# A change to a kernel

A Trainium2 kernel in Tile for eight cores. Each change is traced through the code before it is run; then its result is given, and at the end why.

## The inputs

From the reference program:

~~~python
D_MODEL = 2048
BATCH = 1
SEQ = 256
DEPTH = 1
CHUNK = 64
M_WIDTH = D_MODEL // 2
R_WIDTH = D_MODEL - M_WIDTH
M_HEADS = 4
M_HEAD_DIM = M_WIDTH // M_HEADS
R_BLOCKS = 8
R_BLOCK_DIM = R_WIDTH // R_BLOCKS
CONV_WIDTH = 4
LRU_C = 8.0
N_GROUPS = 4
EXPERTS_PER_GROUP = 8
N_EXPERTS = N_GROUPS * EXPERTS_PER_GROUP
TOP_K = 2
D_EXPERT = D_MODEL // 4
MOE_BLOCK = 128
EPS = 1e-6
IN_SPLITS = [M_WIDTH, M_WIDTH, M_WIDTH, M_WIDTH, M_HEADS, M_HEADS, R_WIDTH, R_WIDTH]
IN_WIDTH = sum(IN_SPLITS)
kernel_name = 'hybrid_mlstm_rglru_hmoe_block'
_first_inputs = setup_float32
_narrow_inputs = setup_float32
~~~

The reference program's inputs, by name, type and shape, before any split over the cores:

~~~text
x: bfloat16 [1, 256, 2048]
c: bfloat16 [1, 2048]
w_ada: bfloat16 [1, 2048, 12288]
b_ada: bfloat16 [1, 12288]
w_in: bfloat16 [1, 2048, 6152]
b_gates: bfloat16 [1, 8]
conv_qk: bfloat16 [1, 4, 2048]
mh_norm_g: bfloat16 [1, 1024]
lru_conv_w: bfloat16 [1, 4, 1024]
lru_conv_b: bfloat16 [1, 1024]
w_lru_a: bfloat16 [1, 8, 128, 128]
b_lru_a: bfloat16 [1, 1024]
w_lru_x: bfloat16 [1, 8, 128, 128]
b_lru_x: bfloat16 [1, 1024]
lru_lambda: bfloat16 [1, 1024]
lru_norm_g: bfloat16 [1, 1024]
w_out: bfloat16 [1, 2048, 2048]
w_group: bfloat16 [1, 2048, 4]
b_group: bfloat16 [1, 4]
w_router: bfloat16 [1, 2048, 32]
b_router: bfloat16 [1, 32]
w_e_gate: bfloat16 [1, 32, 2048, 512]
w_e_up: bfloat16 [1, 32, 2048, 512]
w_e_down: bfloat16 [1, 32, 512, 2048]
final_g: bfloat16 [2048]
~~~

## The kernel

This version passes the check below. Parts that the changes do not touch are left out, as marked.

~~~python
import numpy as np
from contextlib import ExitStack
from concourse import bass, mybir
BF = mybir.dt.bfloat16
F32 = mybir.dt.float32
I32 = mybir.dt.int32
OP = mybir.AluOpType
AF = mybir.ActivationFunctionType
AX = mybir.AxisListType
A4 = ("core_a", "core_b")
A8 = ("core_a", "core_b", "hbm")
ALL = [list(range(8))]
EPS = 1e-6
LN64 = 4.1588830833596715
def input_shard_spec():
    return {
        "mh_norm_g": (None, A4),
        "lru_conv_w": (None, None, A4),
        "lru_conv_b": (None, A4),
        "b_lru_a": (None, A4),
        "b_lru_x": (None, A4),
        "lru_lambda": (None, A4),
# ... lines 23 to 30 left out
def kernel(tc, ins, outs):
    nc = tc.nc
    V, S, G, T, Y = nc.vector, nc.scalar, nc.gpsimd, nc.tensor, nc.sync
    NU = 5
    NF = 12
# ... lines 36 to 47 left out
    pid = nc.partition_id()
    h4 = pid // 2
    par = pid % 2
    with tc.sbuf_pool(name="cst", bufs=1) as cst, tc.sbuf_pool(name="wring", bufs=11) as wring, \
            tc.sbuf_pool(name="big", bufs=3) as big, tc.sbuf_pool(name="sm", bufs=2) as sm, \
            tc.psum_pool(name="pa", bufs=4) as pa, tc.psum_pool(name="pb", bufs=4) as pb:
        def bank(pool=pb):
            return pool.tile([128, 512], F32, name="bank")
        def wtile():
            return wring.tile([128, 4096], BF, name="w")
        def bigt(dt=BF):
            return big.tile([128, 4096], BF, name="bigt")
        ag1 = cst.tile([128, 8, 4], F32, name="ag1")
        agh = cst.tile([128, 8, 42], F32, name="agh")
        yall = cst.tile([128, 8, 2, 256], BF, name="yall")
        x1all = cst.tile([128, 8, 2, 256], BF, name="x1all")
        lgall = cst.tile([128, 8, 2, 37], F32, name="lgall")
        rs = yall
        fin = x1all
        fss = cst.tile([128, 8, 2], F32, name="fss")
        stream = []
        def dep(inst, other, sync=False):
            tc.add_manual_dep(inst.ins, other.ins.name, mybir.DependencyInfo(mybir.DependencyClass.Sync if sync else mybir.DependencyClass.NoSync, mybir.DependencyReason.DATA), reason="order")
        def bulk1(out, in_, **kw):
            d = Y.dma_start(out=out, in_=in_, **kw)
            if len(stream) >= 4:
                dep(d, stream[-4], True)
            stream.append(d)
        def bulk(out, in_, split, n=4, **kw):
            for q in range(n):
                if split == 1 and out.shape[1] == 2 and n == 4:
                    o, i = out[:, q // 2, (q % 2) * 1024:(q % 2 + 1) * 1024], in_[:, q // 2, (q % 2) * 1024:(q % 2 + 1) * 1024]
                else:
                    w = out.shape[1] // n
                    o, i = out[:, q * w:(q + 1) * w], in_[:, q * w:(q + 1) * w]
                bulk1(o, i, **kw)
        def table(name, after):
            p = S.preload_act_table_set(name)
            if after is not None:
                dep(p, after)
            return p
        cT = cst.tile([128, 16], BF, name="cT")
        Y.dma_start(out=cT[:], in_=ins["c"][0].rearrange("(p a) -> p a", a=16))
        brow2 = cst.tile([2, 256], BF, name="brow2")
        prow = cst.tile([14, 256], BF, name="prow")
        cq = ins["conv_qk"][0].rearrange("j (g c) -> j g c", g=2)
        Y.dma_start(out=prow[0:4, :], in_=cq[:, 0, bass.ds(h4 * 256, 256)])
        x_sb = big.tile([128, 2, 2048], BF, name="bigt")
        xv = ins["x"][0].rearrange("(t p) c -> p t c", p=128)
        Y.dma_start(out=x_sb[:, 0], in_=xv[:, 0])
        Y.dma_start(out=x_sb[:, 1], in_=xv[:, 1])
        idf = cst.tile([128, 128], F32, name="idf")
        G.memset(idf[:], 0.0)
        G.affine_select(out=idf[:], in_=idf[:], compare_op=OP.not_equal, fill=1.0, base=0, pattern=[[-1, 128]], channel_multiplier=1)
        brow = cst.tile([6, 256], BF, name="brow")
        G.dma_start(out=brow[:], in_=ins["b_ada"][0].rearrange("(s r c) -> s r c", s=6, r=8)[:, bass.ds(pid, 1), :].rearrange("s r c -> s (r c)"))
        G.dma_start(out=brow2[:], in_=ins["b_ada"][0].rearrange("(s h r c) -> s h r c", s=6, h=4, r=2)[5, bass.ds(h4, 1)].rearrange("h r c -> (h r) c"))
        G.dma_start(out=prow[4:8, :], in_=cq[:, 1, bass.ds(h4 * 256, 256)])
        for i, n in enumerate(["mh_norm_g", "lru_conv_b", "b_lru_a", "b_lru_x", "lru_lambda", "lru_norm_g"]):
            G.dma_start(out=prow[8 + i:9 + i, :], in_=ins[n][:])
        G.dma_start(out=prow[0:4, :], in_=ins["lru_conv_w"][0], cond=par > 0)
        wav = ins["w_ada"][0].rearrange("(p a) (s r c) -> p a s r c", p=128, s=6, r=8)
        wada = {}
        def load_ada(s):
            t = wtile()
            v = t[:].rearrange("p (a c) -> p a c", c=256)
            bulk(v, wav[:, :, s, bass.ds(pid, 1), :].rearrange("p a r c -> p a (r c)"), 8)
            wada[s] = v
        load_ada(1)
        load_ada(0)
        wr = cst.tile([128, 2, 36], BF, name="wr")
        bg = cst.tile([1, 8], BF, name="bg")
        brt = cst.tile([1, 36], BF, name="brt")
        fgb = cst.tile([128, 256], BF, name="fgb")
        wlr = cst.tile([128, 2, 2, 128], BF, name="wlr")
        oh = cst.tile([128, 192], F32, name="oh")
        xsh = cst.tile([128, 2, 256], BF, name="xsh")
        wiv = ins["w_in"][0].rearrange("(a p) c -> p a c", p=128)
        c0 = par * 4104
        def load_in(c, cond=None, n=4):
            t = wtile()
            v = t[:].rearrange("p (a c) -> p a c", c=256)
            kw = dict(n=n) if cond is None else dict(cond=cond, n=n)
            bulk(v, wiv[:, :, bass.ds(c, 256)], 8, **kw)
            return v
        evn = par < 1
        wA = load_in(h4 * 256 + c0)
        wB = load_in(h4 * 256 + c0 + 1024)
        wg = cst.tile([128, 16, 8], BF, name="wg")
        Y.dma_start(out=wg[:], in_=wiv[:, :, 4096:4104])
        G.dma_start(out=oh[:], in_=sel_tab[bass.ds(pid, 1), :].rearrange("o c -> (o c)").partition_broadcast(128))
        G.dma_start(out=bg[:], in_=ins["b_gates"][:])
        Y.dma_start(out=wlr[:, 0], in_=ins["w_lru_a"][0].rearrange("n c d -> c n d"), cond=par > 0)
        Y.dma_start(out=wlr[:, 1], in_=ins["w_lru_x"][0].rearrange("n c d -> c n d"), cond=par > 0)
        wC = load_in(h4 * 256 + 2048, evn, 2)
        wD = load_in(h4 * 256 + 3072, evn, 2)
        for q, w in enumerate((wC, wD)):
            bulk(w, wav[:, :, 5, bass.ds(h4 * 2 + q, 1), :].rearrange("p a r c -> p a (r c)"), 8, n=1, cond=par > 0)
        Y.dma_start(out=xsh[:], in_=xv[:, :, bass.ds(pid * 256, 256)])
        G.dma_start(out=wr[:, :, 0:4], in_=ins["w_group"][0].rearrange("(i p) c -> p i c", p=128))
        G.dma_start(out=wr[:, :, 4:36], in_=ins["w_router"][0].rearrange("(i p) c -> p i c", p=128))
        G.dma_start(out=brt[:, 0:4], in_=ins["b_group"][:])
        G.dma_start(out=brt[:, 4:36], in_=ins["b_router"][:])
        load_ada(3)
        load_ada(4)
        load_ada(2)
        wo_t = wtile()
        wo = wo_t[:].rearrange("p (a c) -> p a c", c=256)
        bulk(wo, ins["w_out"][0].rearrange("(a p) c -> p a c", p=128), 8)
        Y.dma_start(out=fgb[:], in_=ins["final_g"][:].partition_broadcast(128))
        def load_whole(e, cond=None):
            kw = {} if cond is None else dict(cond=cond)
            tl = []
            for k, n_ in enumerate(("w_e_gate", "w_e_up", "w_e_down")):
                src = ins[n_][0][bass.ds(e, 1)].rearrange("r a b -> (r a) b").rearrange("(a p) f -> p a f", p=128)
                n = 8 if k < 2 else 2
                for q in range(2):
                    t = wtile()
                    v = t[:].rearrange("p (a f) -> p a f", a=n)
                    bulk(v, src[:, q * n:(q + 1) * n, :], n // 2, **kw)
                    tl.append(v)
            return tl
        def load_half(e, cond=None, pieces=4):
            kw = dict(n=pieces) if cond is None else dict(cond=cond, n=pieces)
            tl = []
            for k, n_ in enumerate(("w_e_gate", "w_e_up", "w_e_down")):
                src = ins[n_][0][bass.ds(e, 1)].rearrange("r a b -> (r a) b")
                t = wtile()
                if k < 2:
                    v = t[:].rearrange("p (a f) -> p a f", f=256)
                    bulk(v, src.rearrange("(a p) f -> p a f", p=128)[:, :, bass.ds(par * 256, 256)], 8, **kw)
                else:
                    v = t[:].rearrange("p (a f) -> p a f", f=2048)
                    bulk(v, src.rearrange("(h a p) f -> p h a f", p=128, a=2)[:, bass.ds(par, 1)].rearrange("p h a f -> p (h a) f"), 1, **kw)
                tl.append(v)
            return tl
        wex0 = load_whole(pid)
        wex1 = load_half(h4 + 8)
        idb = cst.tile([128, 128], BF, name="idb")
        V.tensor_copy(idb[:], idf[:])
        onef = cst.tile([128, 128], F32, name="onef")
        V.memset(onef[:], 1.0)
        zrow = cst.tile([1, 128], BF, name="zrow")
        V.memset(zrow[:], 0.0)
        oneb = cst.tile([128, 256], BF, name="oneb")
        V.memset(oneb[:], 1.0)
        e6 = cst.tile([6, 6, 2], BF, name="e6")
        V.memset(e6[:], 0.0)
        V.tensor_copy(e6[:, :, 0], idf[0:6, 0:6])
        upf = cst.tile([128, 128], F32, name="upf")
        G.affine_select(out=upf[:], in_=onef[:], compare_op=OP.is_ge, fill=0.0, base=0, pattern=[[1, 128]], channel_multiplier=-1)
        sub = cst.tile([128, 128], BF, name="sub")
        G.affine_select(out=sub[:], in_=oneb[:, 0:128], compare_op=OP.is_gt, fill=0.0, base=0, pattern=[[1, 128]], channel_multiplier=-1)
        neg = cst.tile([128, 128], F32, name="neg")
        V.tensor_scalar(neg[:], upf[:], -1e30, 1e30, OP.mult, OP.add)
        iot = cst.tile([128, 256], BF, name="iot")
        G.iota(iot[:], pattern=[[1, 256]], base=1, channel_multiplier=0, allow_small_or_imprecise_dtypes=True)
        epst = cst.tile([128, 3], F32, name="epst")
# ... lines 206 to 209 left out
        def rsq(out, ssum, scale, tb=None):
            i = S.activation(out, ssum, AF.Ln, bias=eps, scale=scale)
            if tb is not None:
                dep(i, tb)
            return S.activation(out, out, AF.Exp, scale=-0.5)
        with tc.collective(replica_groups=ALL, sems=11, shared_outs=[ag1[:], agh[:], yall[:], x1all[:], lgall[:], fss[:]]) as cc:
            ct = sm.tile([128, 16], F32, name="ct")
# ... lines 217 to 220 left out
            cs = sm.tile([128, 16], F32, name="cs")
            V.tensor_tensor(cs[:], ct[:], cT[:], OP.mult)
            chl = cst.tile([128, 16, 2], BF, name="chl")
            V.tensor_copy(chl[:, :, 0], cs[:])
            V.tensor_tensor(chl[:, :, 1], cs[:], chl[:, :, 0], OP.subtract)
            mod = cst.tile([128, 6, 2], F32, name="mod")
            def adaln(segs, after=None):
                p = bank()
                pv = p[:, 0:24].rearrange("p (s i k) -> p s i k", s=6, i=2)
                for s in segs:
                    for i in range(2):
                        m = T.matmul(pv[:, s, i, :], brow[:, i * 128:(i + 1) * 128], e6[:, s, :], start=True, stop=False)
                        if after is not None:
                            dep(m, after)
                        for a in range(16):
                            after_ = T.matmul(pv[:, s, i, :], wada[s][:, a, i * 128:(i + 1) * 128], chl[:, a, :], start=False, stop=(a == 15))
                lo, hi = min(segs), max(segs) + 1
                V.tensor_reduce(mod[:, lo:hi, :].rearrange("p s i -> p (s i)"), pv[:, lo:hi].rearrange("p s i k -> p (s i) k"), AX.X, OP.add)
                return after_
            ss = cst.tile([128, 3], F32, name="ss")
            rst = cst.tile([128, 2], F32, name="rst")
            sq = big.tile([128, 2, 2048], BF, name="bigt")
# ... lines 243 to 253 left out
            for g in range(4):
                pt = bank(pa)
                pv = pt[:].bitcast(BF).rearrange("p (a t c) -> p a t c", a=4, t=2)
                for k in range(4):
                    for t in range(2):
                        i = T.transpose(pv[:, k, t, :], xn[:, t, (4 * g + k) * 128:(4 * g + k + 1) * 128], idb[:])
                        if lastT is not None:
                            dep(i, lastT)
                        lastT = i
                if g % 2 == 0:
                    V.tensor_copy(xT_t[:, g * 1024:(g + 1) * 1024], pt[:].bitcast(BF))
                elif g == 1:
                    S.copy(xT_t[:, g * 1024:(g + 1) * 1024], pt[:].bitcast(BF))
                else:
                    V.tensor_copy(xT_t[:, 3072:3584], pt[:].bitcast(BF)[:, 0:512])
                    S.copy(xT_t[:, 3584:4096], pt[:].bitcast(BF)[:, 512:1024])
                if g == 1:
                    lastT = adaln([0], lastT)
            my1 = cst.tile([128, 4], F32, name="my1")
# ... lines 273 to 277 left out
            pc = cst.tile([128, 2, 14], F32, name="pc")
# ... lines 279 to 289 left out
            dg = mx.tile([128, 2, 2, 4, 128], BF, name="dg")
# ... lines 291 to 294 left out
            rawA = mx.tile([128, 2, 259], BF, name="rawA")
            rawB = mx.tile([128, 2, 259], BF, name="rawB")
# ... lines 297 to 307 left out
            ls = cst.tile([128, 2], F32, name="ls")
            lab = sm.tile([128, 2], F32, name="lab")
# ... lines 310 to 328 left out
            def conv(k, raw, p, after=None):
                for i in range(2):
                    for j in range(4):
                        m = T.matmul(p[:, i * 256:(i + 1) * 256], dg[:, k, i, j, :], raw[:, i, j:j + 256], start=(j == 0), stop=(j == 3))
                        if after is not None:
                            dep(m, after)
                            after = None
                return m
# ... lines 337 to 344 left out
            ysend = cst.tile([128, 2, 256], BF, name="ysend")
            payh = cst.tile([128, 42], F32, name="payh")
            G.memset(payh[:], 0.0)
            gm = mx.tile([128, 2, 2, 4], F32, name="gm")
            V.tensor_tensor(gm[:].rearrange("p t k c -> p (t k) c"), gp[:, 0:16].rearrange("p (t c) -> p t c", c=4),
                            oh[:, 32:36].unsqueeze(1).broadcast_to([128, 4, 4]), OP.mult)
            gif = mx.tile([128, 2, 2], F32, name="gif")
            V.tensor_reduce(gif[:].rearrange("p t k -> p (t k)"), gm[:].rearrange("p t k c -> p (t k) c"), AX.X, OP.add)
            ig, fg = gif[:, :, 0], gif[:, :, 1]
            lf = mx.tile([128, 2], F32, name="lf")
            ab = mx.tile([128, 2], F32, name="ab")
# ... lines 356 to 361 left out
            lfb = mx.tile([128, 2, 128], F32, name="lfb")
# ... lines 363 to 365 left out
            def cums(after):
                dep(T.matmul(fp[:, 0:1], upf[:], lf[:, 0:1], start=True, stop=True), after)
                T.matmul(fp[:, 1:2], onef[:], lf[:, 0:1], start=True, stop=False)
                T.matmul(fp[:, 1:2], upf[:], lf[:, 1:2], start=False, stop=True)
                T.matmul(fp[:, 256:384], lfb[:, 0], upf[:], start=True, stop=True)
                T.matmul(fp[:, 384:512], lfb[:, 0], onef[:], start=True, stop=False)
                return T.matmul(fp[:, 384:512], lfb[:, 1], upf[:], start=False, stop=True)
            m = inproj(wB, rawB, m, cums)
            xr = mx.tile([128, 2, 256], F32, name="xr")
            xrb = mx.tile([128, 2, 256], BF, name="xrb")
# ... lines 376 to 378 left out
            ac = mx.tile([128, 2], F32, name="ac")
            V.tensor_tensor(ac[:], ig, fp[:, 0:2], OP.subtract)
            acb = mx.tile([128, 2], F32, name="acb")
            V.tensor_scalar(acb[:], ac[:], -LN64, None, OP.add)
            dgA = mx.tile([128, 2, 128], F32, name="dgA")
            for t in range(2):
                V.tensor_scalar(dgA[:, t], idf[:], ac[:, t:t + 1], None, OP.mult)
            wrf = cst.tile([128, 2, 36], F32, name="wrf")
            G.tensor_copy(wrf[:], wr[:])
            b8 = cst.tile([1, 36], F32, name="b8")
            G.tensor_scalar(b8[:], brt[:], 0.125, None, OP.mult)
            with tc.If(evn) as cnd:
# ... lines 391 to 393 left out
                zer = mx.tile([128, 256], F32, name="zer")
                V.memset(zer[:], 0.0)
                M = mx.tile([128, 256], F32, name="M")
                V.tensor_tensor_scan(M[:], ap[:, 0:256], zer[:], 0.0, OP.max, OP.max)
                X = mx.tile([128, 3, 128], F32, name="X")
# ... lines 399 to 401 left out
                E = mx.tile([128, 3, 128], F32, name="E")
                dep(S.activation(E[:, 0:2], X[:, 0:2], AF.Exp, bias=acb[:, 0:1], scale=-1.0), tb)
                S.activation(E[:, 2], X[:, 2], AF.Exp, bias=acb[:, 1:2], scale=-1.0)
                emb = mx.tile([128, 256], F32, name="emb")
# ... lines 406 to 410 left out
                for k, p in enumerate((cvA, cvB)):
                    th = mx.tile([128, 512], F32, name=f"th{k}")
                    lastk = S.activation(th[:], p[:], AF.Tanh, scale=0.5)
                    dep(lastk, tb)
                    qt = mx.tile([128, 2, 256], BF, name=f"qk{k}")
# ... lines 416 to 418 left out
                va = mx.tile([128, 2, 256], BF, name="va")
# ... lines 420 to 433 left out
                P = mx.tile([128, 3, 128], BF, name="P")
                V.tensor_tensor(P[:].rearrange("p a c -> p (a c)"), sp[:, 0:384], E[:].rearrange("p a c -> p (a c)"), OP.mult)
                og = mx.tile([128, 2, 256], F32, name="og")
                gh = mx.tile([128, 2], F32, name="gh")
                V.tensor_scalar(gh[:], pc[:, :, 8], 0.5, None, OP.mult)
                def oproj(i, lo, hi, p, after):
                    for a in range(lo, hi):
                        m = T.matmul(p[:, 0:256], wD[:, a, i * 128:(i + 1) * 128], hnT[:, a], start=(a == 0), stop=(a == 15))
                        if after is not None:
                            dep(m, after)
                            after = None
                    return m
# ... lines 446 to 451 left out
                den = mx.tile([128, 256], F32, name="den")
                d2 = mx.tile([128, 256], BF, name="d2")
# ... lines 454 to 459 left out
                nsq = mx.tile([128, 2, 256], BF, name="nsq")
# ... lines 461 to 474 left out
                ng = mx.tile([128, 2, 256], F32, name="nog")
# ... lines 476 to 488 left out
            with cnd.Else():
                hb = mx.tile([128, 2, 2], F32, name="hb")
# ... lines 491 to 493 left out
                for k in range(2):
                    p = bank()
                    tt = mx.tile([128, 2, 256], F32, name=f"tg{k}")
# ... lines 497 to 511 left out
                aa = mx.tile([128, 2, 256], F32, name="og")
# ... lines 513 to 515 left out
                ge = mx.tile([128, 2, 256], F32, name="th0")
                gq = mx.tile([128, 2, 256], F32, name="th1")
                V.scalar_tensor_tensor(gq[:], gr, 0.044715, gr, OP.mult, OP.mult)
                V.scalar_tensor_tensor(gq[:], gq[:], 1.0, gr, OP.add, OP.mult)
                tl_ = mx.tile([128, 2, 256], F32, name="tl")
# ... lines 521 to 537 left out
                ysq = mx.tile([128, 2, 256], BF, name="nsq")
                sp = bank()
                rr = mx.tile([128, 2, 256], F32, name="nog")
# ... lines 541 to 551 left out
            lt = lts.enter_context(tc.sbuf_pool(name="lt", bufs=2, reuse_waits="tile"))
            inc = cc.remote_dma_broadcast_einops(yall[:], ysend[:], remote_sem=cc.sems[1], repeat="R p i c -> S p R i c")
            lastT = adaln([3])
            shb = lt.tile([128, 2, 128], F32, name="shb2", bufs=1)
# ... lines 556 to 565 left out
            sc2 = cst.tile([128, 2], F32, name="sc2")
            V.tensor_scalar(sc2[:], mod[:, 4, :], 1.0, None, OP.add)
            wsc = cst.tile([128, 2, 36], F32, name="wsc")
# ... lines 569 to 571 left out
            xshT = cst.tile([128, 2, 256], F32, name="xshT")
# ... lines 573 to 585 left out
            x1T = cst.tile([128, 2, 256], F32, name="x1T")
            x1b = cst.tile([128, 2, 256], BF, name="x1b")
            sqT = lt.tile([128, 2, 256], F32, name="sqT", bufs=1)
            xsT = lt.tile([128, 2, 256], BF, name="xsT", bufs=1)
            pay = cst.tile([128, 2, 37], F32, name="pay")
# ... lines 591 to 630 left out
            rot = [0]
            def nxt():
                rot[0] += 1
                return P8[5 + rot[0] % 3]
            cc.wait_inc(cc.sems[2], inch, acquire=[agh[:]])
            lb = lt.tile([128, 36], F32, name="lb", bufs=1)
            V.tensor_reduce(lb[:], agh[:, :, 2:38].rearrange("p r c -> p c r"), AX.X, OP.add)
            cc.wait_inc(cc.sems[4], incl, acquire=[lgall[:]])
            lg = lt.tile([128, 2, 37], F32, name="lg", bufs=1)
            V.tensor_reduce(lg[:].rearrange("p t c -> p (t c)"), lgall[:].rearrange("p r t c -> p (t c) r"), AX.X, OP.add)
            r2 = cst.tile([128, 2], F32, name="r2")
            rsq(r2[:], lg[:, :, 36], 1.0 / 2048, tbr)
            L = lt.tile([128, 2, 36], F32, name="L", bufs=1)
            lgb = lt.tile([128, 2], BF, name="lgb", bufs=1)
# ... lines 645 to 650 left out
            gx = lt.tile([128, 2], F32, name="gx", bufs=1)
            V.tensor_reduce(gx[:], L[:, :, 0:4], AX.X, OP.max)
            ge = lt.tile([128, 2, 4], F32, name="gexp", bufs=1)
            V.tensor_tensor(ge[:], L[:, :, 0:4], gx[:].unsqueeze(2).broadcast_to([128, 2, 4]), OP.subtract)
            pen = lt.tile([128, 2, 4], F32, name="pen", bufs=1)
            V.tensor_scalar(pen[:], ge[:], 0.0, -1e30, OP.is_lt, OP.mult)
            S.activation(ge[:], ge[:], AF.Exp)
            Lm = lt.tile([128, 2, 4, 8], F32, name="Lm", bufs=1)
            for t in range(2):
                V.tensor_tensor(Lm[:, t], L[:, t, 4:36].rearrange("p (g e) -> p g e", g=4), pen[:, t].unsqueeze(2).broadcast_to([128, 4, 8]), OP.add)
            m8 = lt.tile([128, 2, 8], F32, name="m8", bufs=1)
            for t in range(2):
                V.max(m8[:, t], Lm[:, t].rearrange("p g e -> p (g e)"))
            sel = lt.tile([128, 2, 32], F32, name="sel", bufs=1)
            selb = lt.tile([128, 2, 32], BF, name="selb", bufs=1)
            for t in range(2):
                V.tensor_scalar(sel[:, t], Lm[:, t].rearrange("p g e -> p (g e)"), m8[:, t, 1:2], None, OP.is_ge)
            V.tensor_copy(selb[:], sel[:])
            pp = nxt()
            T.matmul(pp[:, 0:32], sub[:], selb[:, 0], start=True, stop=True)
            T.matmul(pp[:, 32:64], oneb[:, 0:128], selb[:, 0], start=True, stop=False)
            T.matmul(pp[:, 32:64], sub[:], selb[:, 1], start=False, stop=True)
            T.matmul(pp[:, 64:96], oneb[:, 0:128], selb[:, 0], start=True, stop=False)
            T.matmul(pp[:, 64:96], oneb[:, 0:128], selb[:, 1], start=False, stop=True)
            wm = nxt()
            for _ in range(7):
                T.matmul(wm[0:64, 0:256], selb[:].rearrange("p t e -> p (t e)"), iot[:], start=True, stop=True)
            psel = lt.tile([128, 2, 32], F32, name="psel", bufs=1)
            V.scalar_tensor_tensor(psel[:].rearrange("p t e -> p (t e)"), pp[:, 0:64], 1.0, sel[:].rearrange("p t e -> p (t e)"), OP.add, OP.mult)
            ps_ = lt.tile([128, 2, 6], F32, name="ps_", bufs=1)
            ws = lt.tile([128, 2, 6], F32, name="ws", bufs=1)
            t8 = lt.tile([128, 2, 8], F32, name="t8", bufs=1)
            oh8 = oh[:, 0:8].unsqueeze(1).broadcast_to([128, 2, 8])
            V.tensor_tensor(t8[:], psel[:, :, 0:8], oh8, OP.mult)
            V.tensor_reduce(ps_[:, :, 0:1], t8[:], AX.X, OP.add)
            Sel = lt.tile([128, 6, 2, 128], BF, name="Sel", bufs=1)
            Wsl = lt.tile([128, 6, 2, 128], BF, name="Wsl", bufs=1)
            def select(j, after=None):
                for t in range(2):
                    i = V.tensor_scalar(Sel[:, j, t], iot[:, 0:128], ps_[:, t, j:j + 1], r2[:, t:t + 1], OP.is_equal, OP.mult)
                    if after is not None:
                        dep(i, after)
                return i
            lsel = select(0)
            t32 = lt.tile([128, 2, 32], F32, name="t32", bufs=1)
            oh32 = oh[:, 140:172].unsqueeze(1).broadcast_to([128, 2, 32])
            cnt = lt.tile([128, 32], F32, name="cnt", bufs=1)
            dep(V.tensor_copy(cnt[:], pp[:, 64:96]), lsel)
            fi = lt.tile([1, 16], F32, name="fi", bufs=1)
            tk = lt.tile([1, 2, 32], F32, name="tk", bufs=1)
            G.memset(fi[:], 0.0)
            ohF = [oh[:, 0:32], oh[:, 140:172]]
            for j in range(2):
                V.tensor_tensor(tk[:, j], cnt[0:1], ohF[j][0:1], OP.mult)
            V.tensor_reduce(fi[:, 0:2], tk[:], AX.X, OP.add)
            V.tensor_scalar(fi[:, 0:2], fi[:, 0:2], 64.0, 128.0, OP.max, OP.min)
            ci0 = cst.tile([1, 2], I32, name="ci0")
            lci0 = V.tensor_copy(ci0[:], fi[:, 0:2])
            big_ = lt.tile([128, 32], F32, name="big_", bufs=1)
            i = V.tensor_scalar(big_[:], cnt[:], 128.0, None, OP.is_gt)
            dep(i, lci0)
            ne = lt.tile([128, 32], F32, name="ne", bufs=1)
            V.scalar_tensor_tensor(ne[:], cnt[:], 0.0, oh[:, 76:108], OP.is_gt, OP.mult)
            V.tensor_tensor(ne[:], ne[:], big_[:], OP.add)
            cum = lt.tile([128, 32], F32, name="cum", bufs=1)
            V.tensor_tensor_scan(cum[:], onef[:, 0:32], ne[:], 0.0, OP.mult, OP.add)
            beg = lt.tile([128, 32], F32, name="beg", bufs=1)
            V.tensor_tensor(beg[:], cum[:], ne[:], OP.subtract)
            qq = lt.tile([128, NU], F32, name="qq", bufs=1)
            V.scalar_tensor_tensor(qq[:], oh[:, 172:177], cum[:, 31:32], oh[:, 180:185], OP.mult, OP.add)
            V.scalar_tensor_tensor(qq[:], qq[:], 0.0, oh[:, 36:41], OP.is_gt, OP.mult)
            q1 = qq[:].unsqueeze(2).broadcast_to([128, NU, 32])
            def perU(a, p=128):
                return a.unsqueeze(1).broadcast_to([p, NU, 32])
            U = lt.tile([128, NU, 32], F32, name="U", bufs=1)
            kk = lt.tile([128, NU, 32], F32, name="kk", bufs=1)
            V.tensor_tensor(U[:], perU(cum[:]), q1, OP.is_ge)
            V.tensor_tensor(kk[:], q1, perU(beg[:]), OP.subtract)
            V.scalar_tensor_tensor(U[:], kk[:], 0.0, U[:], OP.is_gt, OP.mult)
            Uk = U
            U = lt.tile([128, 4, 32], F32, name="U4", bufs=1)
# ... lines 732 to 734 left out
            ci = cst.tile([1, 16], I32, name="ci")
            ti = lt.tile([1, 4, 32], F32, name="ti", bufs=1)
            V.tensor_tensor(ti[:], U[0:1, 0:4], oh[0:1, 44:76].unsqueeze(1).broadcast_to([1, 4, 32]), OP.mult)
            V.tensor_reduce(fi[:, 8:12], ti[:], AX.X, OP.add)
            V.tensor_reduce(fi[:, 12:13], U[0:1, 1], AX.X, OP.add)
            V.tensor_reduce(fi[:, 13:14], U[0:1, 2:4].rearrange("p u e -> p (u e)"), AX.X, OP.add)
            lci = V.tensor_copy(ci[:, 8:16], fi[:, 8:16])
            i = V.tensor_scalar(kk[:], kk[:], 1.0, 128.0, OP.subtract, OP.mult)
            dep(i, lci)
            V.tensor_tensor(kk[:], kk[:], perU(oh[:, 108:140]), OP.add)
            off = lt.tile([128, NU], F32, name="off", bufs=1)
            V.tensor_tensor(kk[:], kk[:], Uk[:], OP.mult)
            V.tensor_reduce(off[:], kk[:], AX.X, OP.add)
            V.tensor_tensor(off[:, 2:3], off[:, 2:3], off[:, 3:4], OP.add)
            V.tensor_copy(off[:, 3:4], off[:, 4:5])
            tj = lt.tile([1, 4, 32], F32, name="tj", bufs=1)
            V.tensor_tensor(tj[:], U[0:1, 0:4], cnt[0:1, :].unsqueeze(1).broadcast_to([1, 4, 32]), OP.mult)
            V.tensor_reduce(fi[:, 2:6], tj[:], AX.X, OP.add)
            V.tensor_tensor(fi[:, 2:6], fi[:, 2:6], off[0:1, 0:4], OP.subtract)
            V.tensor_scalar(fi[:, 2:6], fi[:, 2:6], 64.0, 128.0, OP.max, OP.min)
            ci2 = cst.tile([1, 4], I32, name="ci2")
            lci2 = V.tensor_copy(ci2[:], fi[:, 2:6])
            eid = Y.value_load(ci[0:1, 8:9], min_val=0, max_val=31)
            wexu = [load_whole(eid)]
# ... lines 759 to 766 left out
            nm = lt.tile([128, 2], F32, name="nm", bufs=1)
            V.tensor_scalar(nm[:], m8[:, :, 0], -1.0, None, OP.mult)
            Pe = lt.tile([128, 2, 32], F32, name="Pe", bufs=1)
            es = lt.tile([128, 2], F32, name="es", bufs=1)
            gs = lt.tile([128, 2], F32, name="gs", bufs=1)
            V.tensor_reduce(gs[:], ge[:], AX.X, OP.add)
            for t in range(2):
                lastexp = S.activation(Pe[:, t], Lm[:, t].rearrange("p g e -> p (g e)"), AF.Exp, bias=nm[:, t:t + 1])
                V.scalar_tensor_tensor(Pe[:, t], sel[:, t], 1.0, Pe[:, t], OP.mult, OP.mult, accum_out=es[:, t:t + 1])
            tbs = table("silu_and_others", lastexp)
            V.tensor_tensor(es[:], es[:], gs[:], OP.mult)
            V.reciprocal(es[:], es[:])
            for t in range(2):
                V.tensor_scalar(Pe[:, t], Pe[:, t], es[:, t:t + 1], None, OP.mult)
            cc.wait_inc(cc.sems[3], inc, acquire=[x1all[:]])
            acc = lt.tile([128, 2, 2048], BF, name="acc", bufs=1)
            snd_t = lt.tile([128, 4096], BF, name="snd", bufs=1)
            yl = lt.tile([128, 3, 2048], BF, name="yl", bufs=1)
            pcl = lt.tile([128, 3, 2, 128], BF, name="pcl", bufs=1)
            regs = {}
            def shape_of(j):
                src = ci0[0:1, j:j + 1] if j < 2 else ci2[0:1, j - 2:j - 1]
                cv = T.value_load(src, min_val=64, max_val=128)
                rg = T.shape_register(3 + j % 2)
                regs[j] = (rg, T.move_shape([rg], [[(1, cv)]]))
            def dmm(j, o, l, rr_, **kw):
                if j < 0:
                    return T.matmul(o, l, rr_, **kw)
                rg, mv = regs[j]
                m = T.matmul(o.shape_from_register(rg), l, rr_.shape_from_register(rg), **kw)
                tc.add_manual_dep(m.ins, mv.ins.name, mybir.DependencyInfo(mybir.DependencyClass.NoSync, mybir.DependencyReason.DATA), reason="shape")
                return m
            def evict(o, p, c):
                if c % 2:
                    return V.tensor_copy(o, p[:])
                return S.copy(o, p[:])
            def gather(j):
                xg_t = bigt()
                xg = xg_t[:, 0:2048].rearrange("p (a c) -> p a c", c=128)
                for g in range(4):
                    p = P8[(0, 1, 2, 4)[g]]
                    for k in range(4):
                        a = 4 * g + k
                        for t in range(2):
                            dmm(j or -1, p[:, k * 128:(k + 1) * 128], x1all[:, a // 2, t, a % 2 * 128:(a % 2 + 1) * 128], Sel[:, j, t, :], start=(t == 0), stop=(t == 1))
                    if g == 1 and j == 0:
                        shape_of(0)
                        shape_of(1)
                    bias = agh[:, 2 * g:2 * g + 2, 0:2]
                    if g % 2 == 0:
                        last = V.tensor_tensor(xg[:, 4 * g:4 * g + 4].rearrange("p (r i) c -> p r i c", i=2), p[:].rearrange("p (r i c) -> p r i c", i=2, c=128),
                                               bias.unsqueeze(3).broadcast_to([128, 2, 2, 128]), OP.add)
                    else:
                        for k in range(4):
                            S.activation(xg[:, 4 * g + k], p[:, k * 128:(k + 1) * 128], AF.Identity, bias=agh[:, 2 * g + k // 2, k % 2:k % 2 + 1])
                return xg, last
            def slotT(j, out):
                pt = nxt()
                for t in range(2):
                    T.transpose(pt[:].bitcast(BF)[:, t * 128:(t + 1) * 128], Wsl[:, j, t, :], idb[:])
                V.tensor_copy(out.rearrange("p t c -> p (t c)"), pt[:].bitcast(BF)[:, 0:256])
            def addacc():
                for c in range(4):
                    for t in range(2):
                        p = nxt()
                        for b in range(2):
                            T.matmul(p[:], pcl[:, b, t, :], yl[:, b, c * 512:(c + 1) * 512], start=(b == 0), stop=(b == 1))
                        evict(acc[:, t, c * 512:(c + 1) * 512], p, t)
                G.memset(pcl[:, 0:2], 0.0)
            def expert(j, wg_, nh, wd):
                xg, last = gather(j)
                if j == 2:
                    addacc()
                hh = lt.tile([128, 4, 128], BF, name="hh")
                for k in range(2):
                    p = P8[3 + k]
                    T.matmul(p[:, 0:nh * 128], zrow[:], zrow[:].unsqueeze(1).broadcast_to([1, nh, 128]), start=True, stop=False)
                    for a in range(16):
                        for ht in range(nh):
                            dmm(j, p[:, ht * 128:(ht + 1) * 128], wg_(k, a)[:, ht * 128:(ht + 1) * 128], xg[:, a, :], start=False, stop=(a == 15 and ht == nh - 1))
                    if k == 0:
                        si = lt.tile([128, 512], F32, name="si", bufs=1)
                        dep(S.activation(si[:, 0:nh * 128], p[:, 0:nh * 128], AF.Silu), tbs)
                    else:
                        for q in range(nh // 2):
                            last = V.tensor_tensor(hh[:, 2 * q:2 * q + 2].rearrange("p h c -> p (h c)"), si[:, q * 256:(q + 1) * 256], p[:, q * 256:(q + 1) * 256], OP.mult)
                for n in {0: (1,), 1: (2,), 2: (3, 4, 5)}.get(j, ()):
                    select(n, last)
                    wsel(n)
                b = j % 2 if j < 4 else 2
                slotT(j, pcl[:, b])
                ps4 = P8[5:8] + P8[0:1]
                for ht in range(nh):
                    for c in range(4):
                        T.matmul(ps4[c][:], hh[:, ht, :], wd(ht)[:, c * 512:(c + 1) * 512], start=(ht == 0), stop=(ht == nh - 1))
                for c in range(4):
                    evict(yl[:, b, c * 512:(c + 1) * 512], ps4[c], c)
                return last
            V.tensor_tensor(t32[:], psel[:], oh32, OP.mult)
            V.tensor_reduce(ps_[:, :, 1:2], t32[:], AX.X, OP.add)
            V.tensor_tensor(t8[:], Pe[:, :, 0:8], oh8, OP.mult)
            V.tensor_reduce(ws[:, :, 0:1], t8[:], AX.X, OP.add)
            V.tensor_tensor(t32[:], Pe[:], oh32, OP.mult)
            V.tensor_reduce(ws[:, :, 1:2], t32[:], AX.X, OP.add)
            def wsel(j):
                for t in range(2):
                    V.tensor_scalar(Wsl[:, j, t], iot[:, 0:128], ps_[:, t, j:j + 1], ws[:, t, j:j + 1], OP.is_equal, OP.mult)
            wsel(0)
            nw = nc.values_load(ci[0:1, 12:13], min_val=0, max_val=1)
            nh_ = nc.values_load(ci[0:1, 13:14], min_val=0, max_val=2)
            last = expert(0, lambda k, a: wex0[2 * k + a // 8][:, a % 8], 4, lambda ht: wex0[4 + ht // 2][:, ht % 2])
            for t in range(2):
                tm = lt.tile([128, 4, 32], F32, name="tm", bufs=2)
                i = V.tensor_tensor(tm[:], U[:], psel[:, t].unsqueeze(1).broadcast_to([128, 4, 32]), OP.mult)
                dep(i, lci2)
                dep(i, last)
                V.tensor_reduce(ps_[:, t, 2:6], tm[:], AX.X, OP.add)
                V.tensor_tensor(ps_[:, t, 2:6], ps_[:, t, 2:6], off[:, 0:4], OP.subtract)
            for t in range(2):
                tw = lt.tile([128, 4, 32], F32, name="tm", bufs=2)
                V.tensor_tensor(tw[:], U[:], Pe[:, t].unsqueeze(1).broadcast_to([128, 4, 32]), OP.mult)
                V.tensor_reduce(ws[:, t, 2:6], tw[:], AX.X, OP.add)
            expert(1, lambda k, a: wex1[k][:, a], 2, lambda ht: wex1[2][:, ht])
            def whole(u):
                wu = wexu[u]
                shape_of(u + 2)
                expert(u + 2, lambda k, a: wu[2 * k + a // 8][:, a % 8], 4, lambda ht: wu[4 + ht // 2][:, ht % 2])
            def half(u):
                wu = wexh[u]
                shape_of(u + 4)
                expert(u + 4, lambda k, a: wu[k][:, a], 2, lambda ht: wu[2][:, ht])
            whole(0)
            with tc.If(nw > 0):
                whole(1)
            def addhalf():
                for c in range(4):
                    for t in range(2):
                        p = nxt()
                        o = acc[:, t, c * 512:(c + 1) * 512]
                        T.matmul(p[:], pcl[:, 2, t, :], yl[:, 2, c * 512:(c + 1) * 512], start=True, stop=True)
                        V.tensor_tensor(o, o, p[:], OP.add)
            def final(nb):
                for t in range(2):
                    ps4 = P8[1:5] if t == 0 else P8[5:8] + P8[0:1]
                    for c in range(4):
                        p = ps4[c]
                        a_ = acc[:, t, c * 512:(c + 1) * 512]
                        o = snd_t[:, t * 2048 + c * 512:t * 2048 + (c + 1) * 512]
                        if c % 2 == 0:
                            T.matmul(p[:], idb[:], a_, start=True, stop=False)
                        for b in range(nb):
                            T.matmul(p[:], pcl[:, b, t, :], yl[:, b, c * 512:(c + 1) * 512], start=(c % 2 == 1 and b == 0), stop=(b == nb - 1))
                        if c % 2:
                            V.tensor_tensor(o, p[:], a_, OP.add)
                        else:
                            S.copy(o, p[:])
            with tc.If(nh_ < 1) as cnd:
                final(2)
            with cnd.Else():
                half(0)
                with tc.If(nh_ > 1):
                    addhalf()
                    half(1)
                final(3)
            incr = []
            for t in range(2):
                incr.append(cc.remote_dma_broadcast_einops(rs[:, :, t, :], snd_t[:, t * 2048:(t + 1) * 2048], remote_sem=cc.sems[5 + t], rearrange="R p (S c) -> S p R c"))
            x1 = lt.tile([128, 2, 256], F32, name="x1", bufs=1)
            g2b = lt.tile([128, 256], F32, name="g2b", bufs=1)
            g2c = cst.tile([128, 2], F32, name="g2c")
            V.tensor_copy(g2c[:], agh[:, bass.ds(h4 * 2 + 1, 1), bass.ds(par * 2 + 38, 2)].rearrange("p o c -> p (o c)"))
            p = nxt()
            for t in range(2):
                for i in range(2):
                    T.transpose(p[:, (t * 2 + i) * 128:(t * 2 + i + 1) * 128], x1T[:, i, t * 128:(t + 1) * 128], idf[:])
            V.tensor_copy(x1[:].rearrange("p t c -> p (t c)"), p[:])
            p = nxt()
            for i in range(2):
                dgt = lt.tile([128, 128], F32, name="shb")
# ... lines 946 to 948 left out
            zb = cst.tile([128, 2, 256], BF, name="zb")
            zs = cst.tile([128, 2], F32, name="zs")
            ob = big.tile([128, 2, 2048], BF, name="bigt")
            ov = outs[0][0].rearrange("(t p) c -> p t c", p=128)
            incs = []
            for t in range(2):
                cc.wait_inc(cc.sems[5 + t], incr[t], acquire=[rs[:, :, t, :]])
                p = nxt()
                for r in range(8):
                    T.matmul(p[:, 0:256], idb[:], rs[:, r, t, :], start=(r == 0), stop=(r == 7))
                z = lt.tile([128, 256], F32, name="z")
                V.tensor_tensor(z[:], p[:, 0:256], g2b[:], OP.mult)
                V.tensor_tensor(z[:], z[:], x1[:, t], OP.add)
                dmp = lt.tile([128, 256], BF, name="dmp", bufs=1)
# ... lines 963 to 968 left out
            for t in range(2):
                inc, inc2 = incs[t]
                cc.wait_inc(cc.sems[9 + t], inc2, acquire=[fss[:, :, t:t + 1]])
                fs = lt.tile([128, 1], F32, name="fs")
                V.tensor_reduce(fs[:], fss[:, :, t], AX.X, OP.add)
                fr = lt.tile([128, 1], F32, name="fr")
                rsq(fr[:], fs[:], 1.0 / 2048, tbf)
# ... lines 976 to 982 left out
~~~

## The check

Each version is built for the chip and then run in the instruction-level simulator with its race detector on. The run must end, and the outputs must be finite and agree with the reference within bounds. A version can fail by a data race, a semaphore race, a deadlock, NaN or inf, wrong values, a read of memory that it has not written, or a refusal by the build. The simulator fills memory that was never written with NaN and refuses most reads of bytes that still belong to an earlier tile. Tile gives a tile its slot at its first write; tiles of one tag take their slots in the order in which the code first writes them, while other ready work may be reordered; a deadlock over slots is found when the kernel is built. The race detector takes semaphore waits and drains, with what follows from them, as order. Queue order serves between TensorE's matmuls and transposes, except in the row-tile case below; on another engine it does not order a compute instruction's write after an earlier compute instruction's read, whatever the distance. It also counts as data races, when nothing orders them, two engines on one PSUM bank and 32-partition quadrant, reads included; two matmuls from different row tiles of one tiling mode into one bank and quadrant; and two Pool instructions in which different Q7 cores both read or both write the same 16 partitions, the cores being counted from each operand's start partition. A wait on an engine's compute instruction covers its earlier compute instructions. Most reads of SBUF or PSUM bytes last written under another tensor's name are refused, padding included.

## Change 1, to the kernel above

~~~diff
--- before.py
+++ after.py
@@ -141,14 +141,14 @@
         Y.dma_start(out=wlr[:, 1], in_=ins["w_lru_x"][0].rearrange("n c d -> c n d"), cond=par > 0)
         wC = load_in(h4 * 256 + 2048, evn, 2)
         wD = load_in(h4 * 256 + 3072, evn, 2)
-        for q, w in enumerate((wC, wD)):
-            bulk(w, wav[:, :, 5, bass.ds(h4 * 2 + q, 1), :].rearrange("p a r c -> p a (r c)"), 8, n=1, cond=par > 0)
         Y.dma_start(out=xsh[:], in_=xv[:, :, bass.ds(pid * 256, 256)])
         G.dma_start(out=wr[:, :, 0:4], in_=ins["w_group"][0].rearrange("(i p) c -> p i c", p=128))
         G.dma_start(out=wr[:, :, 4:36], in_=ins["w_router"][0].rearrange("(i p) c -> p i c", p=128))
         G.dma_start(out=brt[:, 0:4], in_=ins["b_group"][:])
         G.dma_start(out=brt[:, 4:36], in_=ins["b_router"][:])
         load_ada(3)
+        for q, w in enumerate((wC, wD)):
+            bulk(w, wav[:, :, 5, bass.ds(h4 * 2 + q, 1), :].rearrange("p a r c -> p a (r c)"), 8, n=1, cond=par > 0)
         load_ada(4)
         load_ada(2)
         wo_t = wtile()
@@ -781,8 +781,8 @@
             cc.wait_inc(cc.sems[3], inc, acquire=[x1all[:]])
             acc = lt.tile([128, 2, 2048], BF, name="acc", bufs=1)
             snd_t = lt.tile([128, 4096], BF, name="snd", bufs=1)
-            yl = lt.tile([128, 3, 2048], BF, name="yl", bufs=1)
-            pcl = lt.tile([128, 3, 2, 128], BF, name="pcl", bufs=1)
+            yl = lt.tile([128, 2, 2048], BF, name="yl", bufs=1)
+            pcl = lt.tile([128, 2, 2, 128], BF, name="pcl", bufs=1)
             regs = {}
             def shape_of(j):
                 src = ci0[0:1, j:j + 1] if j < 2 else ci2[0:1, j - 2:j - 1]
@@ -804,7 +804,7 @@
                 xg_t = bigt()
                 xg = xg_t[:, 0:2048].rearrange("p (a c) -> p a c", c=128)
                 for g in range(4):
-                    p = P8[(0, 1, 2, 4)[g]]
+                    p = P8[g]
                     for k in range(4):
                         a = 4 * g + k
                         for t in range(2):
@@ -832,11 +832,26 @@
                         for b in range(2):
                             T.matmul(p[:], pcl[:, b, t, :], yl[:, b, c * 512:(c + 1) * 512], start=(b == 0), stop=(b == 1))
                         evict(acc[:, t, c * 512:(c + 1) * 512], p, t)
-                G.memset(pcl[:, 0:2], 0.0)
+            def fold(b):
+                for c in range(4):
+                    for t in range(2):
+                        p = nxt()
+                        o = acc[:, t, c * 512:(c + 1) * 512]
+                        if t:
+                            T.matmul(p[:], idb[:], o, start=True, stop=False)
+                        T.matmul(p[:], pcl[:, b, t, :], yl[:, b, c * 512:(c + 1) * 512], start=not t, stop=True)
+                        if t:
+                            S.copy(o, p[:])
+                        else:
+                            V.tensor_tensor(o, o, p[:], OP.add)
             def expert(j, wg_, nh, wd):
-                xg, last = gather(j)
+                if j >= 3:
+                    xgs[j] = gather(j)
+                xg, last = xgs[j]
                 if j == 2:
                     addacc()
+                if j == 3:
+                    fold(0)
                 hh = lt.tile([128, 4, 128], BF, name="hh")
                 for k in range(2):
                     p = P8[3 + k]
@@ -850,15 +865,25 @@
                     else:
                         for q in range(nh // 2):
                             last = V.tensor_tensor(hh[:, 2 * q:2 * q + 2].rearrange("p h c -> p (h c)"), si[:, q * 256:(q + 1) * 256], p[:, q * 256:(q + 1) * 256], OP.mult)
-                for n in {0: (1,), 1: (2,), 2: (3, 4, 5)}.get(j, ()):
-                    select(n, last)
-                    wsel(n)
-                b = j % 2 if j < 4 else 2
+                if j == 1:
+                    shape_of(2)
+                if j < 2:
+                    xgs[j + 1] = gather(j + 1)
+                b = (0, 1, 0, 0, 1, 1)[j]
                 slotT(j, pcl[:, b])
-                ps4 = P8[5:8] + P8[0:1]
+                ps4 = P8[5:8] + P8[4:5]
                 for ht in range(nh):
                     for c in range(4):
                         T.matmul(ps4[c][:], hh[:, ht, :], wd(ht)[:, c * 512:(c + 1) * 512], start=(ht == 0), stop=(ht == nh - 1))
+                if j == 0:
+                    late(last)
+                    wsel(1)
+                    select(2, last)
+                elif j < 3:
+                    for n in {1: (2, 3), 2: (4, 5)}[j]:
+                        wsel(n)
+                        if n > 2:
+                            select(n, last)
                 for c in range(4):
                     evict(yl[:, b, c * 512:(c + 1) * 512], ps4[c], c)
                 return last
@@ -874,22 +899,26 @@
             wsel(0)
             nw = nc.values_load(ci[0:1, 12:13], min_val=0, max_val=1)
             nh_ = nc.values_load(ci[0:1, 13:14], min_val=0, max_val=2)
+            def late(last):
+                for t in range(2):
+                    tm = lt.tile([128, 4, 32], F32, name="tm", bufs=2)
+                    i = V.tensor_tensor(tm[:], U[:], psel[:, t].unsqueeze(1).broadcast_to([128, 4, 32]), OP.mult)
+                    dep(i, lci2)
+                    dep(i, last)
+                    V.tensor_reduce(ps_[:, t, 2:6], tm[:], AX.X, OP.add)
+                    V.tensor_tensor(ps_[:, t, 2:6], ps_[:, t, 2:6], off[:, 0:4], OP.subtract)
+                for t in range(2):
+                    tw = lt.tile([128, 4, 32], F32, name="tm", bufs=2)
+                    V.tensor_tensor(tw[:], U[:], Pe[:, t].unsqueeze(1).broadcast_to([128, 4, 32]), OP.mult)
+                    V.tensor_reduce(ws[:, t, 2:6], tw[:], AX.X, OP.add)
+            xgs = {0: gather(0)}
+            select(1, xgs[0][1])
             last = expert(0, lambda k, a: wex0[2 * k + a // 8][:, a % 8], 4, lambda ht: wex0[4 + ht // 2][:, ht % 2])
-            for t in range(2):
-                tm = lt.tile([128, 4, 32], F32, name="tm", bufs=2)
-                i = V.tensor_tensor(tm[:], U[:], psel[:, t].unsqueeze(1).broadcast_to([128, 4, 32]), OP.mult)
-                dep(i, lci2)
-                dep(i, last)
-                V.tensor_reduce(ps_[:, t, 2:6], tm[:], AX.X, OP.add)
-                V.tensor_tensor(ps_[:, t, 2:6], ps_[:, t, 2:6], off[:, 0:4], OP.subtract)
-            for t in range(2):
-                tw = lt.tile([128, 4, 32], F32, name="tm", bufs=2)
-                V.tensor_tensor(tw[:], U[:], Pe[:, t].unsqueeze(1).broadcast_to([128, 4, 32]), OP.mult)
-                V.tensor_reduce(ws[:, t, 2:6], tw[:], AX.X, OP.add)
             expert(1, lambda k, a: wex1[k][:, a], 2, lambda ht: wex1[2][:, ht])
             def whole(u):
                 wu = wexu[u]
-                shape_of(u + 2)
+                if u:
+                    shape_of(u + 2)
                 expert(u + 2, lambda k, a: wu[2 * k + a // 8][:, a % 8], 4, lambda ht: wu[4 + ht // 2][:, ht % 2])
             def half(u):
                 wu = wexh[u]
@@ -898,16 +927,9 @@
             whole(0)
             with tc.If(nw > 0):
                 whole(1)
-            def addhalf():
-                for c in range(4):
-                    for t in range(2):
-                        p = nxt()
-                        o = acc[:, t, c * 512:(c + 1) * 512]
-                        T.matmul(p[:], pcl[:, 2, t, :], yl[:, 2, c * 512:(c + 1) * 512], start=True, stop=True)
-                        V.tensor_tensor(o, o, p[:], OP.add)
             def final(nb):
                 for t in range(2):
-                    ps4 = P8[1:5] if t == 0 else P8[5:8] + P8[0:1]
+                    ps4 = P8[0:4] if t == 0 else P8[5:8] + P8[4:5]
                     for c in range(4):
                         p = ps4[c]
                         a_ = acc[:, t, c * 512:(c + 1) * 512]
@@ -921,13 +943,13 @@
                         else:
                             S.copy(o, p[:])
             with tc.If(nh_ < 1) as cnd:
-                final(2)
+                final(1)
             with cnd.Else():
                 half(0)
                 with tc.If(nh_ > 1):
-                    addhalf()
+                    fold(1)
                     half(1)
-                final(3)
+                final(2)
             incr = []
             for t in range(2):
                 incr.append(cc.remote_dma_broadcast_einops(rs[:, :, t, :], snd_t[:, t * 2048:(t + 1) * 2048], remote_sem=cc.sems[5 + t], rearrange="R p (S c) -> S p R c"))
~~~

### Trace

1. The hunks, in diff order.
   - Load order: the `par > 0` writes into `wC`, `wD` move from before `xsh` to after `load_ada(3)` (ring `w`, Y queue).
   - `yl` goes from 3 to 2 rows and `pcl` from 3 to 2 (pool `lt`, smaller).
   - `gather` uses `P8[0..3]` instead of 0, 1, 2, 4.
   - `addacc` loses `G.memset(pcl[:, 0:2], 0.0)`; `fold(b)` is new (acc, pcl, yl, banks 5–7).
   - `expert`: gathers 0, 1 and 2 are taken early through `xgs`, with `fold(0)` at j=3, `shape_of(2)` in j=1 and `b = (0,1,0,0,1,1)[j]`. `ps4` becomes banks 5, 6, 7, 4, and select/wsel sit after the down matmuls.
   - The ps_/ws block becomes `late(last)`; `select(1, ...)` is now issued before expert 0.
   - `whole` skips `shape_of(2)`; `addhalf` goes.
   - `final` uses banks 0–3, then 5, 6, 7, 4, with nb 1 or 2.

2. Load order. First writes in ring `w`: ada1, ada0, wA, wB, wC, wD, ada3, ada4, ada2, wo. That is 10 tiles in 11 slots. `wC` and `wD` still get their slots at `load_in(..., evn, 2)`, before ada3. The moved writes claim no slot, so slot order is unchanged. ada3 takes slot seven, which is free, so nothing before the moved writes waits on a later reader. `stream[-4]` always names an earlier DMA, so no cycle arises. The two conditional writes to `wC` are tracked by Tile as a WAW pair, and their conditions are complementary. The Trainium skill, on DMA, says two DMAs through one engine are not ordered without a completion wait; Tile generates that wait from the tile history. Closed.

3. Does any index exceed the smaller `yl`/`pcl`? b for j=0..5 is 0, 1, 0, 0, 1, 1. `addacc` reads 0 and 1, `fold` gets 0 or 1, and `final(2)` reads 0 and 1. The old row 2 was read only by `addhalf` and `final(3)`, both gone. In bounds.

4. Was the removed memset needed? It zeroed `pcl[1]` for the case where `whole(1)` is skipped and `final(2)` still reads b=1. The four runtime cases now:
   - nw=0, nh_=0: `addacc` takes experts 0 and 1; expert 2 overwrites row 0; `final(1)` reads row 0 only. The stale row 1 is not read.
   - nw=1, nh_=0: at j=3 `fold(0)` adds expert 2 to acc, then `slotT(3, pcl[:, 0])` and the evictions rewrite row 0; `final(1)` adds expert 3.
   - nh_=1: `half(0)` writes row 1; `final(2)` adds rows 0 and 1.
   - nh_=2: `half(0)` writes row 1, `fold(1)` adds it, `half(1)` rewrites row 1, `final(2)` closes.
   
   Every unit is counted once in each case.

5. `fold` arithmetic. For t=0: one matmul with `start=not t`=True, then `V.tensor_tensor(o, o, p)`, with one PSUM input. For t=1: `idb @ o` with start=True, then the pcl product with start=False, then `S.copy(o, p)`. Both give acc + contribution. Matmul operands are bf16 in SBUF and `o` is SBUF, so every operand is legal. Tile orders the ScalarE write of `o` after the matmul that reads it, through `p`. In `final`, nb=1 gives stop at b=0; odd c starts at b=0, even c starts at `idb`. Correct.

6. Selection data, writer before reader.
   - Sel 0: `select(0)`. Sel 1: `select(1, xgs[0][1])`, after `ps_[:, :, 1:2]` is reduced and before `gather(1)` inside expert 0.
   - Sel 2: `late(last)` fills `ps_[:, t, 2:6]` in expert 0, then `select(2, last)`; `gather(2)` is in expert 1.
   - Sel 3: expert 1, read in expert 3. Sel 4 and 5: expert 2, read in the halves.
   - Wsl 0: `wsel(0)`. Wsl 1: expert 0, read by `slotT(1)`. Wsl 2 and 3: expert 1, with `ws[2:6]` already from `late`. Wsl 4 and 5: expert 2.
   
   `late` is defined before the call of `expert(0)`, so the name resolves. All present in time.

7. Could the new `dep` edges make a cycle? In expert 0 the VectorE order is hh product (`last`), gather(1) evictions, slotT copy, `late`, wsel(1), select(2), yl evictions. The edges point back to `last`, `lci2` and gather 0's last VectorE op, all earlier in code. `late` needs `U`, `psel`, `off`, `Pe`, none from the down matmuls. Tag `tm` has four tiles in two slots; the last two each wait for a VectorE reduce already ahead of them. No cycle.

8. Shapes. `shape_of(0)` and `shape_of(1)` come in `gather(0)` at g=1 and load registers 3 and 4. Expert 0 uses 3; `gather(1)` and expert 1's gate/up use 4. Then `shape_of(2)` rewrites 3, and `gather(2)` and expert 2 use 3. `whole(1)` sets 4 before `gather(3)`; the halves set 3 and 4 before theirs. In code order each register holds the right value. Could the move for j=2 overtake j=0's matmuls? They lie a full expert earlier; the printed dep covers only move-before-use, and whether Tile tracks register reuse is not printed. This stays a small open risk, though the move is emitted only somewhat earlier than before.

9. PSUM banks. Expert 0 writes `P8[3]` (gate) and `P8[4]` (up); `gather(1)` then writes `P8[3]`, after the Silu read, ordered by Tile. `ps4` ends with `P8[4]`, whose reader is the hh product, which the down matmul needs anyway through `hh`. slotT's bank is 5, 6 or 7 and is copied to `pcl` before `ps4` reuses it. The Trainium skill's PSUM page makes two engines on one bank and quadrant a collision; Tile serialises such same-bank pairs of two engines within one tile.

10. Columns beyond the runtime count. `gather(1)` writes only cv of each 128 columns, yet the eviction reads all 512. `gather(0)` passes `j or -1` = -1, so it writes banks 0–3 in full, and expert 0's `zrow` matmul rewrites all 512 of `P8[3]`. So every byte read later was written, under the same tile. The stale columns land in `xg` as finite values, and the gate/up matmuls read only cv columns, the rest staying zero from `zrow`. With nh=2 in expert 1, columns 256–511 of `P8[3]` keep `gather(1)` data, finite. Closed.

11. Tag `bigt`, 3 slots. At most two `xg` tiles are needed at once: `gather(j+1)` comes after expert j's gate/up in code, and expert 1's tile is released before a fourth is required. `gather(2)` takes a third slot while older tiles are already read out. `ob` comes later. Earlier `bigt` users have gone by then, as far as the printed lines show.

12. No certain fault was met. The riskiest new access is the read of `pcl`/`yl` after the memset went; it is closed by `final(1)`, by `half(0)` writing row 1 before `final(2)` reads it, and by `fold(0)` preceding the overwrite of row 0. Next is the early `gather(2)`, closed by `shape_of(2)` and by `select(2, last)` in expert 0. The open remainder is the reuse of shape register 3. The forecast is a pass.

Verdict before the run: it passes the check (chance of passing: 82 in 100).

### Result

The version passed the check.

## Why change 1 passed

A near version read memory that it had not written, or went out of bounds:

~~~text
concourse.bass_interp.WorkerFailure: Worker process crashed during simulation: 1 (exit code 1), 2 (exit code 1), 3 (exit code 1), 4 (exit code 1), 5 (exit code 1), 6 (exit code 1), 7 (exit code 1), 8 (exit code 1)
Worker 1 raised RuntimeError: Attempt to read data for sbuf tensor ps__1249 (id: 133) accessed memory that's potentially conflicting with
- rawB_464 (line 296, id: 67)
(The other workers' errors are in this exception's `raised`, and on stderr.)
~~~

From that version to this one:

~~~diff
--- before.py
+++ after.py
@@ -877,4 +877,5 @@
                         T.matmul(ps4[c][:], hh[:, ht, :], wd(ht)[:, c * 512:(c + 1) * 512], start=(ht == 0), stop=(ht == nh - 1))
                 if j == 0:
+                    late(last)
                     wsel(1)
                     select(2, last)
@@ -899,18 +900,19 @@
             nw = nc.values_load(ci[0:1, 12:13], min_val=0, max_val=1)
             nh_ = nc.values_load(ci[0:1, 13:14], min_val=0, max_val=2)
+            def late(last):
+                for t in range(2):
+                    tm = lt.tile([128, 4, 32], F32, name="tm", bufs=2)
+                    i = V.tensor_tensor(tm[:], U[:], psel[:, t].unsqueeze(1).broadcast_to([128, 4, 32]), OP.mult)
+                    dep(i, lci2)
+                    dep(i, last)
+                    V.tensor_reduce(ps_[:, t, 2:6], tm[:], AX.X, OP.add)
+                    V.tensor_tensor(ps_[:, t, 2:6], ps_[:, t, 2:6], off[:, 0:4], OP.subtract)
+                for t in range(2):
+                    tw = lt.tile([128, 4, 32], F32, name="tm", bufs=2)
+                    V.tensor_tensor(tw[:], U[:], Pe[:, t].unsqueeze(1).broadcast_to([128, 4, 32]), OP.mult)
+                    V.tensor_reduce(ws[:, t, 2:6], tw[:], AX.X, OP.add)
             xgs = {0: gather(0)}
             select(1, xgs[0][1])
             last = expert(0, lambda k, a: wex0[2 * k + a // 8][:, a % 8], 4, lambda ht: wex0[4 + ht // 2][:, ht % 2])
-            for t in range(2):
-                tm = lt.tile([128, 4, 32], F32, name="tm", bufs=2)
-                i = V.tensor_tensor(tm[:], U[:], psel[:, t].unsqueeze(1).broadcast_to([128, 4, 32]), OP.mult)
-                dep(i, lci2)
-                dep(i, last)
-                V.tensor_reduce(ps_[:, t, 2:6], tm[:], AX.X, OP.add)
-                V.tensor_tensor(ps_[:, t, 2:6], ps_[:, t, 2:6], off[:, 0:4], OP.subtract)
-            for t in range(2):
-                tw = lt.tile([128, 4, 32], F32, name="tm", bufs=2)
-                V.tensor_tensor(tw[:], U[:], Pe[:, t].unsqueeze(1).broadcast_to([128, 4, 32]), OP.mult)
-                V.tensor_reduce(ws[:, t, 2:6], tw[:], AX.X, OP.add)
             expert(1, lambda k, a: wex1[k][:, a], 2, lambda ht: wex1[2][:, ht])
             def whole(u):
~~~

The easiest place to break is the moved `select(2, last)`. It now runs in expert 0, because `gather(2)` is taken early, inside expert 1. `select` reads `ps_[:, t, j:j + 1]`, so for j=2 it reads column 2 of `ps_`. Before expert 0 only column 0 (`ps_[:, :, 0:1]`) and column 1 (`ps_[:, :, 1:2]`) have been written. Columns 2 to 5 are filled only by the block with `V.tensor_reduce(ps_[:, t, 2:6], ...)` and the subtraction of `off`. In this version `late(last)` issues that block directly before `wsel(1)` and `select(2, last)`, so the writer precedes the reader in code and Tile orders the pair.

The near version issued the block after `expert(0, ...)` returned, so the read came first. A writer later in code cannot serve an earlier read. The message names a read of `ps__1249` on bytes conflicting with `rawB_464`. It names no instruction, but the only reader there of an unfilled column is `select(2, last)`: `wsel(1)` reads column 1, and the later selects follow the block. The rule deciding it is the check's, seen in the message: most reads of bytes still belonging to an earlier tile are refused. In the kernel before the change, `select(2)` ran in expert 1, after the block.

The removed `pcl` memset is covered by `final(1)`, by `half(0)` writing row 1 before `final(2)` reads it, and by `fold(0)` before row 0 is rewritten.

On a chip. No chip run of this version is shown, and a pass in the simulator leaves that open.

The trace in hindsight. The forecast was right. Step 6 decided it: "`late(last)` fills `ps_[:, t, 2:6]` in expert 0, then `select(2, last)`" is exactly the order the near version lacked. Step 12 ranked the `pcl`/`yl` read above it, though both are closed. Recounted: ten `w` tiles up to `wo`, rows 0, 1, 0, 0, 1, 1, and registers 3 and 4 alternating agree with the code.

Step 8 left the rewriting of shape register 3 open, since no printed line orders it against expert 0's matmuls; the pass settles it for this simulator run only. Step 11 rested partly on left-out lines for the earlier `bigt` users; the pass shows no slot deadlock in the build.

To carry over. When a read is moved earlier to software-pipeline a loop, check for each column it reads, not only for each tile, that the writing instruction comes before it in code. Here `ps_` was already partly written, and only columns 2 to 5 were missing.
